# A change to a kernel

A Trainium2 kernel in Tile. Each change is traced through the code before it is run; then its result is given, and at the end why.

## The inputs

From the reference program:

~~~python
D_MODEL = 1024
BATCH = 1
SEQ = 1024
DEPTH = 2
N_MIXERS = 2
N_MLSTM_LAYERS = (DEPTH + 1) // 2
N_CONV_LAYERS = DEPTH // 2
MLSTM_INNER = 2 * D_MODEL
MLSTM_HEADS = 4
MLSTM_HEAD_DIM = MLSTM_INNER // MLSTM_HEADS
QKV_BLOCK = 4
MLSTM_CONV = 4
CHUNK = 64
CONF_KERNEL = 31
D_FF = 2816
FFN_CONV = 3
EPS = 1e-6
kernel_name = "hybrid_mlstm_conformer_convffn_adaln"
_first_inputs = setup_inputs
_narrow_inputs = setup_inputs
~~~

The reference program's inputs, by name, type and shape:

~~~text
x: float32 [1, 1024, 1024]
c: float32 [1, 1024]
ada_w: float32 [2, 1024, 6144]
ada_b: float32 [2, 6144]
norm_mix_g: float32 [2, 1024]
norm_ffn_g: float32 [2, 1024]
final_g: float32 [1024]
mlstm_w_up: float32 [1, 1024, 4096]
mlstm_conv_w: float32 [1, 4, 2048]
mlstm_conv_b: float32 [1, 2048]
mlstm_wq: float32 [1, 512, 4, 4]
mlstm_wk: float32 [1, 512, 4, 4]
mlstm_wv: float32 [1, 512, 4, 4]
mlstm_w_if: float32 [1, 6144, 8]
mlstm_b_if: float32 [1, 8]
mlstm_ln_w: float32 [1, 2048]
mlstm_skip: float32 [1, 2048]
mlstm_w_down: float32 [1, 2048, 1024]
conf_w_pw1: float32 [1, 1024, 2048]
conf_b_pw1: float32 [1, 2048]
conf_dw_w: float32 [1, 31, 1024]
conf_dw_b: float32 [1, 1024]
conf_ln_g: float32 [1, 1024]
conf_ln_b: float32 [1, 1024]
conf_w_pw2: float32 [1, 1024, 1024]
conf_b_pw2: float32 [1, 1024]
ffn_w_up: float32 [2, 1024, 5632]
ffn_conv_w: float32 [2, 3, 5632]
ffn_conv_b: float32 [2, 5632]
ffn_w_down: float32 [2, 2816, 1024]
~~~

## The kernel

This version passes the check below. Parts that the changes do not touch are left out, as marked.

~~~python
from contextlib import ExitStack
from itertools import chain
import concourse.bass as bass
import concourse.tile as tile
from concourse import mybir
from concourse._compat import with_exitstack
F32 = mybir.dt.float32
F32R = mybir.dt.float32r
AF = mybir.ActivationFunctionType
ALU = mybir.AluOpType
PSUM = bass.MemoryType.PSUM
DRAM = bass.MemoryType.DRAM
P = 128
D = 1024
S = 1024
DEPTH = 2
KB = D // P
HS = 512
NHALF = S // HS
INNER = 2048
IB = INNER // P
HEADS = 4
CB = IB // HEADS
DH = INNER // HEADS
NJ = S // P
# ... lines 26 to 31 left out
LINE = 64
BIG = 1.0e30
GUARD_MAX = 1.0e17
PAR = {}
_n = 0
for _name, _w in (
# ... lines 38 to 42 left out
    ("mcb", IB),
    ("lnw", IB),
    ("skip", IB),
    ("fcw", DEPTH * FK * 2 * FB),
    ("fcb", DEPTH * 2 * FB),
# ... lines 48 to 54 left out
    ("wq", IB * 4),
    ("wv", IB * 4),
# ... lines 57 to 65 left out
NCON = _n
# ... lines 67 to 72 left out
def trunk(ctx, tc, a):
    nc = tc.nc
    v, sc, gp, pe = nc.vector, nc.scalar, nc.gpsimd, nc.tensor
    dma = nc.sync.dma_start
    main = ctx.enter_context(tc.tile_pool(name="main", bufs=1))
    hpool = ctx.enter_context(tc.tile_pool(name="hpool", bufs=16))
    wpool = ctx.enter_context(tc.tile_pool(name="wpool", bufs=3))
    tpool = ctx.enter_context(tc.tile_pool(name="tpool", bufs=4))
    psum = ctx.enter_context(tc.tile_pool(name="psum", bufs=8, space=PSUM))
    dpool = ctx.enter_context(tc.tile_pool(name="dpool", bufs=1, space=DRAM))
    def phase(name, bufs=1, side=None):
        return tc.tile_pool(name=name, bufs=bufs, side=side, reuse_waits="tile")
    uid = [0]
    def nm(s):
        uid[0] += 1
        return f"{s}_{uid[0]}"
    def ps(shape=(P, HS)):
        return psum.tile(list(shape), F32, tag="ps", name=nm("ps"), padded_shape=[P, HS])
# ... lines 91 to 97 stand in the diff
        dims = {
            "ada_b": (DEPTH, 48),
            "gmix": (DEPTH, KB),
            "gffn": (DEPTH, KB),
            "mcw": (MK, IB),
            "fcw": (DEPTH, FK, 2 * FB),
            "fcb": (DEPTH, 2 * FB),
# ... lines 105 to 112 left out
        return par[:, o + i : o + i + left]
    ones = main.tile([P, P], F32, name="ones")
    gp.memset(ones, 1.0)
# ... lines 116 to 118 left out
    def open_x(side):
        x_es[0] = ExitStack()
        pool = x_es[0].enter_context(phase(nm("xpool"), side=side))
        x_[0] = pool.tile([P, KB, S], F32, name=nm("x"))
        acc_[0] = pool.tile([P, HS], F32, name=nm("acc"))
    def close_x():
        x_es[0].close()
    mod = main.tile([P, DEPTH, 48], F32, name="mod")
    sclA = main.tile([P, DEPTH, 2, KB], F32, name="sclA")
    ada_ = []
    def raw_tile(pool=wpool, bufs=3):
        return pool.tile([P, 1024], F32, tag="raw", name=nm("raw"), bufs=bufs)
    def ada_product(layer, b):
        crep, take = ada_
        w = take()
        dma(w, a["ada"][layer, b])
        v.scalar_tensor_tensor(w, w, 1.0, crep, ALU.mult, ALU.mult, accum_out=mod[:, layer, b : b + 1])
    def ada_bias(layer, b0, b1):
        o, _ = PAR["ada_b"]
        o += 48 * layer
        m = mod[:, layer, b0:b1]
        v.tensor_tensor(m, m, par[:, o + b0 : o + b1], ALU.add)
    def ada_block(layer, b):
        ada_product(layer, b)
        ada_bias(layer, b, b + 1)
# ... lines 144 to 156 stand in the diff
        v.scalar_tensor_tensor(
            sclA[:, layer, which, k0:k1], mod[:, layer, b + k0 : b + k1], 1.0, g[:, k0:k1], ALU.add, ALU.mult
        )
    def split(raw, out_hi, out_lo, engine=None):
        sc.copy(out_hi, raw)
        (engine or v).tensor_tensor(out_lo, raw, out_hi.bitcast(F32), ALU.subtract)
    def double(pool=wpool, tag="wu", bufs=3):
        return pool.tile([P, 2, 2 * HS], F32R, tag=tag, name=nm(tag), bufs=bufs)
    def load_weight(src, tag="wu", pool=wpool, bufs=3, ahead=30, engine=None, take=None):
        with tc.high_priority(ahead):
# ... lines 167 to 175 left out
            for i in range(2):
                t = take()
                split(r[:, i * n : i * n + n], t[:, 0, :n], t[:, 1, :n], engine)
                w.append(t)
            return w, n // P
    PASS = ((0, 0), (0, 1), (1, 0))
    def proj_k(o, w, acts, k, nk):
        tiles, n = w
        t, c = tiles[k // n], k % n * P
# ... lines 185 to 197 left out
    def inverse_rms(total):
        r = t512()[:, : total.shape[-1]]
        sc.activation(r, total, AF.Sqrt, scale=1.0 / D, bias=epst)
# ... lines 201 to 204 left out
    def htile():
        return operand(hpool)
    HALVES = ((0, HS), (HS, S))
    LAST = ((0, HS), (HS, HS + HS // 2), (HS + HS // 2, S))
    class Norm:
        PARTS = HALVES
        def __init__(self, x, layer, which):
            self.x, self.layer, self.which = x, layer, which
            self.acts = [[], []]
            self.r = [None] * len(self.PARTS)
            self.squared = [0] * len(self.PARTS)
        def affine(self, k):
            layer, which = self.layer, self.which
            b = 24 * which + k
            return sclA[:, layer, which, k : k + 1], mod[:, layer, b : b + 1]
        def square(self, h, k):
            c0, c1 = self.PARTS[h]
            xs = self.x[:, k, c0:c1]
            acc = acc_[0][:, : c1 - c0]
            if k == 0:
                sc.activation(acc, xs, AF.Square)
            else:
                s = t512()[:, : c1 - c0]
                sc.activation(s, xs, AF.Square)
                v.tensor_tensor(acc, acc, s, ALU.add)
            self.squared[h] += 1
        def stats(self, h):
            if self.r[h] is None:
# ... lines 233 to 236 left out
                pe.matmul(o, ones, acc_[0][:, : c1 - c0], start=True, stop=True)
                self.r[h] = inverse_rms(o)
        def apply(self, h, k):
# ... lines 240 to 242 left out
            t = t512()
            v.scalar_tensor_tensor(t, self.x[:, k, h * HS : (h + 1) * HS], A, self.r[h], ALU.mult, ALU.mult)
            hl = htile()
            sc.activation(hl[:, 0], t, AF.Identity, bias=sh)
            v.scalar_tensor_tensor(hl[:, 1], t, sh, hl[:, 0].bitcast(F32), ALU.add, ALU.subtract)
            self.acts[h].append(hl)
    class FfnNorm(Norm):
        def __init__(self, layer):
            super().__init__(x_[0], layer, 1)
            self.spill = dpool.tile([P, KB, S], F32, name=nm("x_d"))
        def plain(self, h, k):
            A, sh = self.affine(k)
            xs = self.x[:, k, h * HS : (h + 1) * HS]
            v.scalar_tensor_tensor(xs, xs, A, self.r[h], ALU.mult, ALU.mult)
            sc.activation(xs, xs, AF.Identity, bias=sh)
            return xs
        def square(self, h, k):
            sl = slice(h * HS, (h + 1) * HS)
            dma(self.spill[:, k, sl], self.x[:, k, sl])
            super().square(h, k)
        def apply(self, h, k):
            xs = self.plain(h, k)
            hl = htile()
# ... lines 266 to 287 stand in the diff
            hl = htile()
            sc.activation(hl[:, 0], xs, AF.Identity, scale=A, bias=sh)
            sc.activation(xs, xs, AF.Identity, scale=A, bias=sh)
            v.tensor_tensor(hl[:, 1], xs, hl[:, 0].bitcast(F32), ALU.subtract)
            self.acts[h].append(hl)
    class FinalNorm(Norm):
        PARTS = LAST
        def __init__(self):
            super().__init__(x_[0], 0, 0)
        def square(self, h, k):
            super().square(h, k)
# ... lines 299 to 301 left out
        def apply(self, h, k):
            c0, c1 = self.PARTS[h]
            xs = self.x[:, k, c0:c1]
            v.tensor_tensor(xs, xs, self.r[h], ALU.mult)
# ... lines 306 to 308 left out
    def follow(make):
        def step(h, m):
            if (h, m) == (0, 0):
                norms.append(make())
# ... lines 313 to 327 left out
    class Ready:
        def __init__(self, make, then):
            self.acts = [[], []]
            self.make, self.then = make, then
# ... lines 332 to 336 left out
    class Weights:
        def __init__(self, srcs):
            self.srcs = list(srcs)
            self.tiles = []
        def load(self, n, **kw):
            while len(self.tiles) < min(n, len(self.srcs)):
                self.tiles.append(load_weight(self.srcs[len(self.tiles)], **kw))
# ... lines 344 to 347 left out
    def up_stream(ws, src, n, lead=3, both=False):
# ... lines 349 to 409 left out
    class Forms:
        LATE = ("s1", "raw1", "raw0")
        def __init__(self, g, val, one, engine=None):
            self.src, self.one, self.engine = (g, val), one, engine
            self.raw = [None, None]
            self.s1_ = None
            self.summed = False
        def load(self, i):
            if self.raw[i] is None:
                self.raw[i] = raw_tile()
                dma(self.raw[i], self.src[i])
            return self.raw[i][:, :HS], self.raw[i][:, HS:]
# ... lines 422 to 431 left out
        def early(self, keep=True):
# ... lines 433 to 451 left out
        def late(self, *what):
# ... lines 453 to 466 left out
    class Seven:
        def __init__(self, forms, right, n):
            self.forms, self.right, self.n = forms, right, n
            self.banks = [None] * 7
            self.done = set()
            self.part = None
# ... lines 473 to 509 left out
    class Operands:
        FORMS = ("b11", "b21", "t1", "t3", "b22", "t2", "t4")
        def __init__(self, p_d, t_d, hx):
            self.p_d, self.t_d, self.hx = p_d, t_d, hx
            self.kept = None
            self.free, self.places, self.right = [], [{}], [None]
        def sums(self, j, g, spare):
            h0, h1 = slice(0, HS), slice(HS, S)
            if j % 2 == 0:
                self.kept = t1, b12 = t512(), t512()
# ... lines 520 to 529 left out
        def take(self):
            pool = self.free.pop(0)
            return operand(pool), pool
        def add(self, n=-1):
            self.places.append({name: [] for name in self.FORMS})
            self.right.append({name: [] for name in self.FORMS})
        def release(self, name):
            self.free += self.places[-2].pop(name)
            right = self.right[-1]
            while len(self.free) >= len(self.FORMS) and len(right["t4"]) < CHUNK // 2:
                self.forms(CHUNK * (len(self.right) - 2) + 2 * len(right["t4"]))
        def forms(self, j):
            b11, b2, t13, t42 = t512(), raw_tile(), self.extra[0](), self.extra[1]()
# ... lines 543 to 545 left out
            dma(t42, self.t_d[j // 2][:, 1])
            halves = lambda t: (t[:, :HS], t[:, HS:])
            (b21, b22), (t1, t3), (t4, t2) = halves(b2), halves(t13), halves(t42)
            for name, src in zip(self.FORMS, (b11, b21, t1, t3, b22, t2, t4)):
                t, place = self.take()
                split(src, t[:, 0], t[:, 1])
# ... lines 552 to 557 stand in the diff
        p_d = [dpool.tile([P, S], F32, name=nm("p_d")) for _ in range(FB)]
        with ExitStack() as es_h:
            hx = es_h.enter_context(phase(nm("hx"), 3 * HALF, side=side))
            t_d = [dpool.tile([P, 2, S], F32, name=nm("t_d")) for _ in range(CHUNK)]
            ops = Operands(p_d, t_d, hx)
            with ExitStack() as es_u:
                ux = es_u.enter_context(phase(nm("ux"), side=side))
                down = ffn_up(layer, normed, p_d, hx, ux, es_u, other, ops)
            open_x(other)
            for k in range(KB):
                dma(x_[0][:, k, :], normed.spill[:, k, :])
            ffn_down(layer, down, p_d, ops, following, other)
    def ffn_up(layer, normed, p_d, hx, ux, es_u, other, ops):
        pairs = {}
        def pair(j, one):
            pairs[j] = Forms(a["fup"][layer, j], a["fup"][layer, FB + j], one)
            pairs[j].early(j >= LEAD)
        LEAD = 3
        for j in range(LEAD):
            pair(j, lambda: operand(hx))
        right = {"b11": normed.acts[0][:HALF], "b21": normed.acts[0][HALF:]}
        seven = [Seven(pairs[j], right, HALF) for j in range(LEAD)]
        u = {}
        def channel(b, pool=ux):
            t = pool.tile([P, S + LINE], F32, tag="u", name=nm("u"), bufs=2 + (pool is ux))
            u[b] = t[:, : FK - 1 + S]
# ... lines 584 to 586 left out
        def evacuate(j, s, q):
# ... lines 588 to 595 left out
            def ready(name, at):
# ... lines 597 to 599 left out
                if name in ("c11", "c12") and {"c11", "c12"} <= s.ready:
                    s.gate = conv(j)
                    sc.activation(s.gate, s.gate, AF.Silu)
# ... lines 603 to 625 left out
        x = normed.x
        at = lambda k, h: x[:, k, h * HS : (h + 1) * HS]
        for name in ("t1", "t3", "b22", "t2", "t4"):
            right[name] = []
        def form(name, src, take):
            t = take()
            split(src, t[:, 0], t[:, 1])
            right[name].append(t)
# ... lines 634 to 638 left out
        low, high = range(HALF), range(HALF, KB)
        for k in low:
            normed.plain(1, k)
# ... lines 642 to 645 left out
        for j in (1, 2):
            pairs[j].first()
            pairs[j].form("s1", pairs[j].s1_)
            if j == 1:
                pairs[0].late("raw1")
        for j in range(LEAD):
            both_of(j, 2)
        for k in high:
            normed.plain(1, k)
        for k in low:
            sub(at(k, 1), at(HALF + k, 1), at(k, 1))
        for k in low:
            form("t3", at(k, 1), near)
        pairs[0].late("raw0")
        pairs[1].late("raw1")
# ... lines 661 to 664 left out
        for k in low:
            sub(at(HALF + k, 1), at(HALF + k, 1), at(k, 0))
        for k in high:
            form("t2", at(k, 1), far)
        for k in high:
            sub(at(k, 0), at(k, 0), at(k, 1))
        for k in high:
            form("t4", at(k, 0), far)
# ... lines 673 to 679 stand in the diff
        def conv(b):
            taps = [pv("fcw", layer, t, b) for t in range(FK)]
            c = rx.tile([P, S], F32, tag="c", name=nm("c"), bufs=2)
            sc.activation(c, body(b), AF.Identity, scale=taps[FK - 1], bias=pv("fcb", layer, b))
            for i in range(FK - 2, -1, -1):
                v.scalar_tensor_tensor(c, u[b][:, i : i + S], taps[i], c, ALU.mult, ALU.add)
            return c
        pairs[1].one = pairs[2].one = more
        pairs[1].late("s2")
        for j, q in ((0, 5), (0, 4), (0, 6), (1, 4), (1, 6), (1, 5), (2, 3), (2, 6), (2, 4), (2, 5)):
            both_of(j, q)
            if (j, q) == (0, 6):
                pairs[2].late("raw1")
            elif (j, q) == (1, 4):
                pairs[1].late("s4")
                pairs[2].late("raw0")
            elif (j, q) == (1, 5):
                pair(LEAD, more)
                pairs[LEAD].load(1)
            elif (j, q) == (2, 6):
                pairs[LEAD].late("s1", "raw1")
        for name in ops.FORMS:
            ops.places[0][name] = [hx if name in ("b22", "t2", "t4") else hpool] * HALF
        ops.add()
        down = None
        for j in range(LEAD, FB):
# ... lines 706 to 715 stand in the diff
                    s.forms.late("raw0")
                evacuate(j, s, q)
                if j + 1 < FB:
                    if q == 1:
                        pair(j + 1, more)
                        pairs[j + 1].load(1)
                    elif q == 6:
                        pairs[j + 1].late("s1", "raw1")
                else:
                    ops.release(PRODUCTS[q][1])
                    if q == 1:
                        down = down_forms(layer, 0, 0, single(wpool, "raw", 3))
                    elif q == 6:
                        down.late("s1", "raw1")
                    elif q == 5:
                        down.late("raw0")
        return down
    def down_forms(layer, c, m, one):
        f = Forms(a["fdownS"][layer, c, m], a["fdownS"][layer, c, m + 1], one)
        f.early()
        f.load(1)
        return f
    def ffn_down(layer, forms, p_d, ops, following, other):
        x = x_[0]
        gate = lambda m: mod[:, layer, 40 + m : 41 + m]
        with phase(nm("dx"), side=other) as dx:
# ... lines 742 to 744 left out
            def last(h):
# ... lines 746 to 750 left out
                acts[h].append(t)
            ws = Weights([a["fdownP"][layer, m] for m in range(KB)])
            place = lambda: ops.take()[0]
            lead = 3
            for c in range(2):
                right = ops.right[-1]
                if c == 0:
                    ops.add()
                s = Seven(forms, right, CHUNK // 2)
# ... lines 760 to 772 left out
                for m in range(0, KB, 2):
# ... lines 774 to 776 left out
                    for n, q in enumerate(ORDER if m else (0, 1, 2, 3, 6, 4, 5)):
# ... lines 778 to 781 left out
                        if m == KB - 2:
                            if c == 0:
                                ops.release(PRODUCTS[q][1])
                            else:
                                ops.free += ops.places[-1].pop(PRODUCTS[q][1])
                        if (m + 2, c) != (KB, 1):
                            if q == 1:
                                forms = down_forms(layer, c + (m + 2) // KB, (m + 2) % KB, one)
                            elif q == 6:
                                forms.late("s1", "raw1")
                            elif q == 5 and m == KB - 2:
                                forms.late("raw0")
                        elif q in (1, 6, 5):
                            ws.load(1 + (1, 6, 5).index(q))
# ... lines 796 to 800 left out
                        if q == 0:
                            k1 = t512()
                            sc.copy(k1, o[0])
# ... lines 804 to 807 left out
                        elif q == 2:
                            k5 = t512()
                            sc.copy(k5, o[2])
                        elif q == 4:
                            v.tensor_tensor(k1, k1, o[4], ALU.add)
                            v.tensor_tensor(k5, k5, k1, ALU.add)
                            residual(k5, gate(m + 1), m + 1, HS)
                            residual(k1, gate(m), m, HS)
                            residual(k1, gate(m + 1), m + 1, 0)
# ... lines 817 to 822 left out
            os = [ps() for _ in range(lead)]
            for k in range(REST):
                for i in range(lead):
                    proj_k(os[i], ws.tiles[i], acts[0], k, REST)
            for h, (c0, c1) in enumerate(LAST if layer == DEPTH - 1 else HALVES):
                for m in range(KB):
                    ws.load(m + 3, take=place)
                    w = ws.tiles[m]
                    at = c0 % HS
                    o = os[m] if not h and m < lead else proj(w, [t[:, :, at : at + c1 - c0] for t in acts[c0 // HS]])
                    residual(o, gate(m), m, c0)
# ... lines 834 to 840 stand in the diff
        v_d = [dpool.tile([NJ, P, DH], F32, name=f"v_d{h}") for h in range(HEADS)]
        rows_d = dpool.tile([2, HEADS, S], F32, name="rows_d")
        if True:
            m4 = keep.tile([P, 2, IB, 4], F32, name="m4")
            biases = keep.tile([P, HEADS, NJ, NJ], F32, name="biases")
            vmean = keep.tile([P, HEADS, NJ], F32, name="vmean")
# ... lines 847 to 853 stand in the diff
                gp.memset(g.bitcast(F32), 0.0)
            grow = k1.tile([16, S], F32, name="grow")
            gtok = k1.tile([P, NJ, 8], F32, name="gtok")
# ... lines 857 to 865 stand in the diff
                wkx = wxt[:, : IB * 16].rearrange("p (j i o) -> p j i o", j=IB, i=4)
                wif = [
                    wxt[:, IB * 16 + n * IB * 32 : IB * 16 + (n + 1) * IB * 32].rearrange(
                        "p (j g o) -> p j g o", j=IB, g=8
                    )
                    for n in range(3)
                ]
                wq = pv("wq").rearrange("p (j o) -> p j o", j=IB)
                wv = pv("wv").rearrange("p (j o) -> p j o", j=IB)
                def fold(out, wsmall, wide, n):
                    b = wsmall.rearrange("p j (u o) -> p j u o", u=1).broadcast_to([P, IB, n, 4])
                    v.tensor_tensor(wide, wide, b, ALU.mult)
                    v.tensor_reduce(out, wide, mybir.AxisListType.X, ALU.add)
                wk4 = mp.tile([P, IB, 4], F32, name="wk4", bufs=1)
                dma(wk4, a["wk"])
                g1 = mp.tile([P, IB, 8], F32, name="g1", bufs=1)
                g1k = mp.tile([P, IB, 8], F32, name="g1k", bufs=1)
                mm = mp.tile([P, IB, 4], F32, name="mm", bufs=1)
# ... lines 884 to 889 left out
                v.tensor_scalar(mm, mm, float(DH) ** -0.5, None, ALU.mult)
                m4r = mp.tile([P, 2, IB, 4], F32R, name="m4r", bufs=1)
# ... lines 892 to 894 left out
            ada_[1] = ada_tiles(k1, 2)
            es_x0.close()
            T1_AT, T1_ENG = IB - 2, v
            with ExitStack() as es_z:
                es_u = ExitStack()
                mp = es_u.enter_context(phase("m1", 2))
                def post(j, u, xc, xr):
                    gs = gst[j % 2]
                    gp.tensor_copy(gs[:, 0:8], g1r[:, 0, j, :].bitcast(F32))
                    gp.tensor_copy(gs[:, 8:16], g1r[:, 1, j, :].bitcast(F32))
                    for h in range(NHALF):
                        sl = slice(h * HS, (h + 1) * HS)
                        og = ps()
                        pe.matmul(og, gs, xr[h][:, 0], start=True, stop=False)
                        pe.matmul(og, gs, xr[h][:, 1], start=False, stop=True)
                        if j == 0:
                            v.tensor_copy(grow[:, sl], og[:16, :])
                        else:
                            v.tensor_tensor(grow[:, sl], og[:16, :], grow[:, sl], ALU.add)
                    bv = mp.tile([P, 160], F32, tag="bv", name=nm("bv"))[:, :137]
                    gp.tensor_tensor(
                        bv[:, 0:128].rearrange("p (n o) -> p n o", o=4),
                        wv[:, j : j + 1, :].broadcast_to([P, 32, 4]),
                        mask4.rearrange("p (n u) -> p n u", u=1).broadcast_to([P, 32, 4]),
                        ALU.mult,
                    )
                    gp.tensor_copy(bv[:, 128:137], g2[:, j, :])
                    vt = mp.tile([P, NJ, P], F32, tag="vt", name=nm("vt"))
                    hd, jj = divmod(j, CB)
                    for J0 in range(0, NJ, 3):
                        n = min(3, NJ - J0)
                        ov = ps()
                        for q in range(n):
                            t0 = MK - 1 + (J0 + q) * P
                            pe.matmul(
                                ov[:, q * 137 : (q + 1) * 137], u[:, t0 : t0 + P], bv, start=True, stop=True
                            )
                        o3 = ov[:, : n * 137].rearrange("p (q c) -> p q c", c=137)
                        sc.copy(vt[:, J0 : J0 + n, :], o3[:, :, 0:128])
                        gt = gtok[:, J0 : J0 + n, :]
                        if j == 0:
                            v.tensor_copy(gt, o3[:, :, 128:136])
                        else:
                            v.tensor_tensor(gt, gt, o3[:, :, 128:136], ALU.add)
                        vm = vmean[:, hd, J0 : J0 + n]
                        o1 = o3[:, :, 136:137].rearrange("p q u -> p (q u)")
                        if jj == 0:
                            v.tensor_copy(vm, o1)
                        else:
                            v.tensor_tensor(vm, vm, o1, ALU.add)
                    dma(v_d[hd][:, :, jj * P : (jj + 1) * P].rearrange("j s c -> s j c"), vt)
                B = normed.acts
                right = {}
                def form(name, p, q, take, engine):
                    right[name] = []
                    for x, y in zip(right[p], right[q]):
                        t = take()
                        d, lo = t512(), t[:, 1]
                        v.tensor_tensor(d, x[:, 0].bitcast(F32), y[:, 0].bitcast(F32), ALU.subtract)
                        engine.tensor_tensor(lo, x[:, 1].bitcast(F32), y[:, 1].bitcast(F32), ALU.subtract)
                        v.tensor_tensor(d, d, lo.bitcast(F32), ALU.add)
# ... lines 956 to 961 stand in the diff
                    sc.copy(us[i][:, MK - 1 + h * HS : MK - 1 + (h + 1) * HS], o)
                    if h == NHALF - 1:
                        u = us[i]
                        xc = xcs[i] = mp.tile([P, S], F32, tag="xc", name=nm("xc"))
                        sc.activation(xc, u[:, MK - 1 :], AF.Identity, scale=pv("mcw", MK - 1, i), bias=pv("mcb", i))
# ... lines 967 to 979 stand in the diff
                            form("t1", "b12", "b11", lambda: operand(zt), T1_ENG)
                        if i == IB - 1:
                            break
                pairs, outs = {}, {}
                def pair(j):
                    pairs[j] = Forms(a["mup"][IB + j], a["mup"][IB + KB + j], z1)
                    pairs[j].early()
                def step(j, q, multiply=True):
# ... lines 988 to 990 left out
                    def tile(n, tag):
                        def get():
                            if (j, n) not in outs:
                                outs[j, n] = zp.tile([P, S], F32, tag=tag, name=nm(tag))
                            return outs[j, n]
                        return get
                    top, bottom = tile(0, "zg"), tile(1, "zv")
                    def ready(name, at):
                        n, h = int(name[1]) - 1, int(name[2]) - 1
                        t = (top, bottom)[n]()
                        sc.activation(t[:, h * HS : (h + 1) * HS], at, AF.Silu)
# ... lines 1002 to 1006 left out
                z1 = single(wpool, "raw", 3)
                for j in both:
                    pair(j)
                pairs[0].late("raw0")
                seven = {j: Seven(pairs[j], right, HALF) for j in both}
# ... lines 1012 to 1018 stand in the diff
                zp = es_z.enter_context(phase("z", 2, side="right"))
                for j in both:
                    step(j, 0, False)
                def gates():
                    v.tensor_scalar(vmean, vmean, -1.0 / DH, None, ALU.mult)
                    og = ps()
                    for J in range(NJ):
                        pe.matmul(
                            og[:, J * 8 : (J + 1) * 8],
                            grow[:, J * P : (J + 1) * P],
                            sel16[:16, :8],
# ... lines 1030 to 1057 left out
                    v.tensor_tensor(tmp, tmp, y, ALU.mult)
                    v.tensor_tensor(lg, lg, tmp, ALU.add)
                    v.scalar_tensor_tensor(lg, f, 0.0, lg, ALU.min, ALU.subtract)
                    v.tensor_tensor_scan(g, ones[:R, :], lg, 0.0, ALU.mult, ALU.add)
# ... lines 1062 to 1066 left out
                    row = gpool.tile([1, 2, HEADS, NJ], F32, name="grow2", bufs=1)
# ... lines 1068 to 1095 left out
                    for d in range(1, NJ):
# ... lines 1097 to 1100 left out
                        v.tensor_tensor(dst, src, row[:, 0, :, d - 1 : NJ - 1], ALU.add)
                    yield
                    ok = ps()
                    pe.matmul(
                        ok[:, : HEADS * NJ * NJ],
                        ones[:1, :],
# ... lines 1107 to 1124 left out
                pairs[0].late("s1", "raw1")
                step(0, 2)
                step(0, 5)
                pairs[1].late("s1", "raw1")
# ... lines 1129 to 1132 left out
                form("t4", "b21", "t2", htile, gp)
                step(0, 4)
                pairs[1].late("raw0")
                for q in (6, 4, 5):
                    if q == 6:
                        step(0, 6)
                    step(1, q)
                    if q == 6:
                        pair(2)
                        pairs[2].load(1)
                    elif q == 4:
                        pairs[2].late("s1", "raw1")
# ... lines 1145 to 1153 stand in the diff
                            pair(j + 1)
                            pairs[j + 1].load(1)
                        elif q == 6 and j + 1 < KB:
                            pairs[j + 1].late("s1", "raw1")
                        if q == 2:
                            next(gate_steps, None)
                scale_of(0, 1, 0, KB)
            es1.close()
            with phase("m2", 2) as mp, phase("m2w", 2) as wp:
                spilled = (hn_d, xc_d, sz_d)
                early = {}
                def tail(n):
                    early[n, 0] = gated(n, 0, spilled, htile())
                    early[n, 1] = gated(n, 1, spilled, htile())
                finish = attention(mp, wp, xc_d, v_d, hn_d, rows_d, m4, biases, vmean, tail)
                def ready(h, k):
                    return early[k, h] if (k, h) in early else gated(k, h, spilled, htile())
                ws = Weights(a["mdown"][m] for m in range(KB))
                ws.load(1, tag="vr", pool=mp, bufs=3)
                stream = up_stream(ws, Ready(ready, finish), KB, 3)
                stream = chain([next(stream)], stream)
        return stream, spilled
    def attention(mp, wp, xc_d, v_d, hn_d, rows_d, m4, biases, vmean, tail):
# ... lines 1177 to 1179 left out
        def load_keys(hd):
            xr, ms = [], []
            for cc in range(CB):
                j = hd * CB + cc
                m = mp.tile([P, 2, P], F32R, tag="ms", name=nm("ms"), bufs=4)
                for i in range(2):
                    gp.tensor_tensor(
# ... lines 1187 to 1189 left out
                        ALU.mult,
                    )
                ms.append(m)
                r = raw_tile()
                dma(r, xc_d[j])
                ts = [htile() for _ in range(NHALF)]
                for h, t in enumerate(ts):
                    split(r[:, h * HS : (h + 1) * HS], t[:, 0], t[:, 1])
                xr.append(ts)
            heads[hd] = [xr, ms, None]
# ... lines 1200 to 1213 left out
        def queries(hd, hf):
            xr, ms, _ = heads[hd]
# ... lines 1216 to 1239 left out
        def scores(hd, hf, I):
            xr = heads[hd][0]
# ... lines 1242 to 1267 left out
            if I == 0:
                un["acc"] = wp.tile([P, HS], F32, tag="acc", name=nm("acc"))
                gp.tensor_copy(un["acc"], w)
            else:
                acc = un["acc"][:, vlo:]
# ... lines 1273 to 1320 left out
        LAG = 2
# ... lines 1322 to 1326 left out
        for n in range(len(items) + LAG):
# ... lines 1328 to 1339 left out
            if n >= LAG:
                hd, hf, I = items[n - LAG]
# ... lines 1342 to 1349 left out
    def gated(j, h, spilled, t):
        hn_d, xc_d, sz_d = spilled
        sl = slice(h * HS, (h + 1) * HS)
        r = raw_tile()
        hn, xc = r[:, :HS], r[:, HS:]
        sz = t512()
        dma(hn, hn_d[j][:, sl])
        dma(xc, xc_d[j][:, sl])
        dma(sz, sz_d[j][:, sl])
        sc.activation(xc, xc, AF.Identity, scale=pv("skip", j))
        v.scalar_tensor_tensor(hn, hn, pv("lnw", j), xc, ALU.mult, ALU.add)
        v.tensor_tensor(hn, hn, sz, ALU.mult)
        split(hn, t[:, 0], t[:, 1])
        return t
    def mlstm_down(stream, spilled, following):
        L = 0
        x = x_[0]
# ... lines 1367 to 1383 stand in the diff
            for h in range(NHALF):
                for m in range(KB):
                    o = proj(load_weight(a["mdown"][KB + m]), g[h])
                    residual(o, gate(m), m, h * HS)
# ... lines 1388 to 1395 stand in the diff
        tail = [b for h in range(NHALF) for j in range(TAIL, KB) for b in (j, KB + j)]
        ws = Weights([a["pw1"][b] for b in order + tail] + [a["pw2"][m] for h in range(NHALF) for m in range(KB)])
        stream = up_stream(ws, normed, len(order), 2)
        stream = chain([next(stream)], stream)
        x_d = dpool.tile([P, KB, S], F32, name="x_d")
        for k in range(KB):
            dma(x_d[:, k, :], x_[0][:, k, :])
        close_x()
        es_y = ExitStack()
        yp = es_y.enter_context(phase("cy", side="right"))
        ys = [yp.tile([P, S], F32, name=f"cy{j}") for j in range(KB)]
        gb2 = yp.tile([P, LINE], F32, name="gb2")[:, :KB]
        scale = [yp.tile([P, HS], F32, name=f"csc{h}") for h in range(NHALF)]
        v.tensor_tensor(gb2, mod[:, L, 16:24], pv("bpw2"), ALU.mult)
        s8 = [[], []]
        def layer_norm(h):
            at = [ys[j][:, h * HS : (h + 1) * HS] for j in range(KB)]
            om = ps()
            for j in range(KB):
                pe.matmul(om, ones, at[j], start=j == 0, stop=j == KB - 1)
            for j in range(KB):
                v.scalar_tensor_tensor(at[j], om, -1.0 / D, at[j], ALU.mult, ALU.add)
            yield
            ov = ps()
            for j in range(KB):
                t = t512()
                sc.activation(t, at[j], AF.Square)
                pe.matmul(ov, ones, t, start=j == 0, stop=j == KB - 1)
            yield
            r = scale[h]
            sc.activation(r, ov, AF.Sqrt, scale=1.0 / D, bias=epst)
            v.reciprocal(r, r)
            yield
            for j in range(KB):
                t = t512()
                v.scalar_tensor_tensor(t, at[j], pv("clng")[:, j : j + 1], r, ALU.mult, ALU.mult)
                sc.activation(t, t, AF.Silu, bias=pv("clnb")[:, j : j + 1])
                s8[h].append(htile())
                split(t, s8[h][j][:, 0], s8[h][j][:, 1])
                yield
        def steps(g, n):
            for _ in range(n):
                next(g, None)
        cp_es = ExitStack()
        cp = cp_es.enter_context(phase("conf", 2))
        dwb4 = cp.tile([P, LINE], F32, name="dwb4", bufs=1)[:, :32]
        dma(dwb4, a["dwb4"])
        phases, us, bands_ = {}, {}, {}
# ... lines 1444 to 1471 left out
        def glu(j, h, o, og):
# ... lines 1473 to 1476 left out
            else:
                if h == 0:
                    us[j] = cp.tile([P, S + LINE], F32, tag="cu", name=nm("cu"), bufs=4)
# ... lines 1480 to 1511 left out
        def filler(n):
            while n and slow:
# ... lines 1514 to 1516 left out
                except StopIteration:
                    slow.pop(0)
        os = {}
        for i, h, o in stream:
            b = order[i]
            os[b, h] = o
            if b >= KB:
                j = b - KB
                glu(j, h, os.pop((j, h)), os.pop((b, h)))
                if h:
                    slow.append(conv_dve(j, 0, S if j < WIDE else HS))
            filler(RATE)
        normed_at = lambda h, b: (ws.get(len(order) + 2 * (KB - TAIL) * h + b), normed.acts[h])
        ready = []
        first = layer_norm(0)
        for h in range(NHALF):
            for j in range(TAIL, KB):
# ... lines 1534 to 1536 left out
                if h and j > TAIL:
                    steps(first, (1, 1, 2)[j - TAIL - 1])
                og = proj(*normed_at(h, n + 1))
                while ready:
                    ready.pop(0)()
# ... lines 1542 to 1544 left out
                if h and j == TAIL:
                    filler(-1)
                    slow += [conv_dve(i, HS, S) for i in range(WIDE, ON_PE)]
                elif h:
                    steps(first, (1, 2, 2)[j - TAIL - 1])
                ready.append(lambda j=j, h=h: conv_pe(j, h))
        steps(first, KB)
        lead = 3
        n0 = len(order) + len(tail)
        ws.load(n0 + lead)
        os = [ps() for _ in range(lead)]
        for k in range(KB):
            for i in range(lead):
                proj_k(os[i], ws.tiles[n0 + i], s8[0], k, KB)
        filler(-1)
# ... lines 1560 to 1565 stand in the diff
            dma(x[:, k, :], x_d[:, k, :])
        steps(second, 1)
        for k in range(KB):
            sc.activation(x[:, k, :], x[:, k, :], AF.Identity, bias=gb2[:, k : k + 1])
        for h in range(NHALF):
            for m in range(KB):
                w = ws.get(n0 + h * KB + m)
# ... lines 1573 to 1603 stand in the diff
    ffn(0, norms[-1], follow(lambda: Norm(x_[0], 1, 0)), "left", "right")
    conformer(norms[-1], follow(lambda: FfnNorm(1)))
    ffn(1, norms[-1], follow(FinalNorm), "right", "left")
    final = norms[-1]
    final.stats(len(LAST) - 1)
    for k in range(KB):
        final.apply(len(LAST) - 1, k)
    close_x()
def layout(inp):
# ... lines 1613 to 1620 left out
    def small(w):
        return w.reshape(IB, P, 4).transpose(1, 0, 2).reshape(P, IB * 4)
# ... lines 1623 to 1643 left out
    par = np.concatenate([parts[k] for k in PAR], axis=1)
    con = np.zeros((P, NCON), np.float32)
    o = CON["ident"][0]
    con[:, o : o + P] = np.eye(P)
    o = CON["posmask"][0]
    con[:, o : o + P] = np.tril(np.full((P, P), BIG), -1)
    o = CON["mask4"][0]
    con[:, o : o + 32] = np.arange(P)[:, None] // 4 == np.arange(32)[None]
    sel16 = np.zeros((P, 48), np.float32)
# ... lines 1653 to 1703 left out
~~~

## The check

Each version is built for the chip and then run in the instruction-level simulator with its race detector on. The run must end, and the outputs must be finite and agree with the reference within bounds. A version can fail by a data race, a semaphore race, a deadlock, NaN or inf, wrong values, a read of memory that it has not written, or a refusal by the build. The simulator fills memory that was never written with NaN and refuses most reads of bytes that still belong to an earlier tile. Tile gives a tile its slot at its first write; tiles of one tag take their slots in the order in which the code first writes them, while other ready work may be reordered; a deadlock over slots is found when the kernel is built.

## Change 1, to the kernel above

~~~diff
--- before.py
+++ after.py
@@ -91,7 +91,6 @@
     def t512(dt=F32, tag="t512"):
         return tpool.tile([P, HS], dt, tag=tag, name=nm(tag))
     par = main.tile([P, NPAR], F32, name="par")
-    dma(par, a["par"])
     def pv(name, *idx):
         o, w = PAR[name]
         i = 0
@@ -144,13 +143,15 @@
     def ada_tiles(pool, bufs):
         return lambda: pool.tile([P, D], F32, tag="ada", name=nm("ada"), bufs=bufs)
     blocks_left = [[(0, b) for b in range(16, 48)], [(1, b) for b in range(48)]]
-    def adas(layer, n):
-        some = blocks_left[layer][:n]
-        del blocks_left[layer][:n]
-        for l, b in some:
-            ada_product(l, b)
-        if some:
-            ada_bias(layer, some[0][1], some[-1][1] + 1)
+    def adas(n):
+        for layer in range(DEPTH):
+            some = blocks_left[layer][:n]
+            del blocks_left[layer][:n]
+            n -= len(some)
+            for l, b in some:
+                ada_product(l, b)
+            if some:
+                ada_bias(layer, some[0][1], some[-1][1] + 1)
     def scale_of(layer, which, k0, k1):
         g = pv("gmix" if which == 0 else "gffn", layer)
         b = 24 * which + 8
@@ -266,22 +267,53 @@
             split(xs, hl[:, 0], hl[:, 1])
             self.acts[h].append(hl)
     class FirstNorm(Norm):
+        EARLY = 2
+        def fetch(self, n):
+            for k in range(len(self.rows), n):
+                tiles = []
+                for b in (KB + k, k):
+                    w = ada_[1]()
+                    dma(w, a["ada"][0, b])
+                    tiles.append((w, b))
+                self.rows.append(tiles)
+        def row(self, k):
+            self.fetch(k + 1)
+            if k < self.known:
+                return
+            self.known = k + 1
+            for w, b in self.rows[k]:
+                v.scalar_tensor_tensor(w, w, 1.0, ada_[0], ALU.mult, ALU.mult, accum_out=mod[:, 0, b : b + 1])
+                ada_bias(0, b, b + 1)
+            scale_of(0, 0, k, k + 1)
+        def __init__(self, *args):
+            super().__init__(*args)
+            self.rows, self.known = [], 0
         def stats(self, h):
             sl = slice(h * HS, (h + 1) * HS)
             if h:
                 for k in range(0, KB, 2):
                     dma(self.x[:, k : k + 2, sl], a["x"][:, k : k + 2, sl])
             o = ps()
-            for k in range(KB):
-                s = t512()
-                sc.activation(s, self.x[:, k, sl], AF.Square)
-                pe.matmul(o, ones, s, start=k == 0, stop=k == KB - 1)
+            if h:
+                for k in range(KB):
+                    s = t512()
+                    sc.activation(s, self.x[:, k, sl], AF.Square)
+                    pe.matmul(o, ones, s, start=k == 0, stop=k == KB - 1)
+            else:
+                acc = t512()
+                sc.activation(acc, self.x[:, 0, sl], AF.Square)
+                for k in range(1, KB):
+                    s = t512()
+                    sc.activation(s, self.x[:, k, sl], AF.Square)
+                    v.tensor_tensor(acc, acc, s, ALU.add)
+                pe.matmul(o, ones, acc, start=True, stop=True)
+                with tc.high_priority(400):
+                    for k in range(self.EARLY):
+                        self.row(k)
             self.r[h] = inverse_rms(o)
         def apply(self, h, k):
-            if h == 0:
-                ada_block(0, 8 + k)
-                ada_block(0, k)
-                scale_of(0, 0, k, k + 1)
+            self.row(k)
+            self.fetch(min(KB, k + 3))
             A, sh = self.affine(k)
             xs = self.x[:, k, h * HS : (h + 1) * HS]
             v.tensor_tensor(xs, xs, self.r[h], ALU.mult)
@@ -552,6 +584,7 @@
                 self.right[-1][name].append(t)
                 self.places[-1][name].append(place)
     HALF = KB // 2
+    LATER = 16
     CHUNK = 8
     REST = FB - 2 * CHUNK
     def ffn(layer, normed, following, side, other):
@@ -673,7 +706,7 @@
         close_x()
         rx = es_u.enter_context(phase(nm("rx"), side=other))
         ops.extra = [lambda t=t: rx.tile([P, 1024], F32, tag=t, name=nm(t)) for t in ("ra", "rb")]
-        if blocks_left[1]:
+        if layer == 0:
             ada_[:] = ops.extra[0](), ops.extra[1]
             dma(ada_[0], crep_d)
         more = single(rx, "w1", 1)
@@ -706,10 +739,10 @@
             s = Seven(pairs.pop(j), right, HALF)
             s.ready = set()
             if j < FB - 1:
-                adas(1, 2 if j < 5 else 1)
-                if layer == 0 and not blocks_left[1]:
-                    scale_of(1, 0, 0, KB)
-                    scale_of(1, 1, 0, KB)
+                if layer == 0 and j > LEAD and len(blocks_left[1]) > LATER:
+                    adas(1)
+                    if len(blocks_left[1]) == LATER:
+                        scale_of(1, 0, 0, KB)
             for n, q in enumerate(ORDER):
                 s.product(q)
                 if n == 0 and s.forms.s1_ is not None and not hasattr(s.forms, "s2"):
@@ -834,7 +867,7 @@
                     following(h, m)
                     if not h and m >= 1 and len(acts[1]) < REST:
                         last(1)
-    def mlstm(normed, x0, keep, k1, es1, es_x0, xp):
+    def mlstm(normed, x0, keep, k1, es1, es_x0, xp, con):
         xc_d = [dpool.tile([P, S], F32, name=f"xc_d{j}") for j in range(IB)]
         sz_d = [dpool.tile([P, S], F32, name=f"sz_d{j}") for j in range(IB)]
         hn_d = [dpool.tile([P, S], F32, name=f"hn_d{j}") for j in range(IB)]
@@ -847,7 +880,6 @@
             mask4 = cv("mask4")
             g2 = k1.tile([P, IB, 9], F32, name="g2")
             sel16 = k1.tile([P, 48], F32, name="sel16")
-            dma(sel16, a["sel16"])
             g1r = k1.tile([P, 2, IB, 8], F32R, name="g1r")
             gst = [k1.tile([P, P], F32R, name=f"gst{i}") for i in range(2)]
             for g in gst:
@@ -857,9 +889,16 @@
             lead = 3
             ws = Weights([a["mup"][j] for j in range(IB)])
             ws.load(1, tag="wux", pool=xp, bufs=1, ahead=0)
+            normed.fetch(1)
+            dma(par, a["par"])
+            dma(sel16, a["sel16"])
+            dma(con, a["con"])
+            ws.load(2, ahead=0)
+            normed.fetch(2)
             ws.load(lead, ahead=0)
             stream = up_stream(ws, normed, IB, lead, True)
             stream = chain([next(stream)], stream)
+            dma(crep_d, crep)
             with phase("m0", 1) as mp:
                 wxt = mp.tile([P, IB * 4 * 4 + 3 * IB * 8 * 4], F32, name="wxt")
                 dma(wxt, a["wx"])
@@ -956,6 +995,7 @@
                         split(d, t[:, 0], t[:, 1])
                         right[name].append(t)
                 us, xcs, xrs = {}, {}, {}
+                LAG = 2
                 for i, h, o in stream:
                     if h == 0:
                         us[i] = conv_tile(mp, MK)
@@ -967,13 +1007,14 @@
                         for t in range(MK - 2, -1, -1):
                             v.scalar_tensor_tensor(xc, u[:, t : t + S], pv("mcw", t, i), xc, ALU.mult, ALU.add)
                         sc.activation(xc, xc, AF.Silu)
-                        xr = mp.tile([P, 2, S], F32R, tag="xr", name=nm("xr"), bufs=2)
+                        xr = mp.tile([P, 2, S], F32R, tag="xr", name=nm("xr"), bufs=3)
                         split(xc, xr[:, 0], xr[:, 1])
                         xrs[i] = [xr[:, :, h * HS : (h + 1) * HS] for h in range(NHALF)]
                         dma(xc_d[i], xcs[i])
-                        adas(0, 1)
-                        if i:
-                            post(i - 1, us.pop(i - 1), xcs.pop(i - 1), xrs.pop(i - 1))
+                        if i >= 3:
+                            adas(1)
+                        if i >= LAG:
+                            post(i - LAG, *(t.pop(i - LAG) for t in (us, xcs, xrs)))
                         if i == T1_AT:
                             right.update(b11=B[0][:HALF], b21=B[0][HALF:], b12=B[1][:HALF], b22=B[1][HALF:])
                             zt = es_z.enter_context(phase("zt", HALF, side="right"))
@@ -1012,7 +1053,8 @@
                 for j in both:
                     seven[j].ready = set()
                     seven[j].product(0)
-                post(IB - 1, us.pop(IB - 1), xcs.pop(IB - 1), xrs.pop(IB - 1))
+                for j in range(IB - LAG, IB):
+                    post(j, *(t.pop(j) for t in (us, xcs, xrs)))
                 es_u.close()
                 tp = es_z.enter_context(phase("z3", 2 * HALF))
                 gpool = es_z.enter_context(phase("m1g", 1))
@@ -1145,9 +1187,9 @@
                 for j in range(2, KB):
                     s = seven[j] = Seven(pairs[j], right, HALF)
                     s.ready = set()
-                    adas(0, 3)
                     for n, q in enumerate(ORDER):
                         step(j, q)
+                        adas(n < 7 - (j > 5))
                         if n == 0:
                             pairs[j].late("raw0")
                         if q == 1 and j + 1 < KB:
@@ -1367,17 +1409,14 @@
         gate = lambda m: mod[:, L, 16 + m : 17 + m]
         for k in range(KB):
             dma(x[:, k, :], a["x"][:, k, :])
-        with phase("m3", 13) as mp:
+        with phase("m3", KB + HALF) as mp:
             g = [[], []]
-            crep = mp.tile([P, D], F32, name="crep1", bufs=1)
-            dma(crep, crep_d)
-            ada_[:] = crep, ada_tiles(mp, 1)
             def gate_next(h):
-                t = mp.tile([P, 2, HS], F32R, tag="go", name=nm("go"))
+                late = h and len(g[h]) >= HALF
+                t = htile() if late else mp.tile([P, 2, HS], F32R, tag="go", name=nm("go"))
                 g[h].append(gated(KB + len(g[h]), h, spilled, t))
             for i, h, o in stream:
                 residual(o, gate(i), i, h * HS)
-                adas(1, 1)
                 if h and i:
                     gate_next(0)
             gate_next(0)
@@ -1388,8 +1427,6 @@
                     following(h, m)
                     if not h:
                         gate_next(1)
-                    if m < KB - 2:
-                        adas(1, 1)
     def conformer(normed, following):
         L = 1
         order = [b for j in range(TAIL) for b in (j, KB + j)]
@@ -1560,6 +1597,10 @@
         ready.pop()()
         cp_es.close()
         open_x("left")
+        ca = es_y.enter_context(phase("ca", side="right"))
+        crep = ca.tile([P, D], F32, name="crep1")
+        dma(crep, crep_d)
+        ada_[:] = crep, ada_tiles(ca, 2)
         x = x_[0]
         second = layer_norm(1)
         for k in range(KB):
@@ -1573,31 +1614,32 @@
                 o = os[m] if not h and m < lead else proj(w, s8[h])
                 residual(o, mod[:, L, 16 + m : 17 + m], m, h * HS)
                 following(h, m)
-                if not h and m >= lead:
-                    steps(second, (1, 1, 2, 3, 3)[m - lead])
+                if not h:
+                    if m >= lead:
+                        steps(second, (1, 1, 2, 3, 3)[m - lead])
+                    adas(2)
+        scale_of(1, 1, 0, KB)
         es_y.close()
     es0, es1 = ExitStack(), ExitStack()
     mkeep = es0.enter_context(phase("mkeep"))
     mk1 = es1.enter_context(phase("mk1"))
     con = mkeep.tile([P, NCON], F32, name="con")
-    dma(con, a["con"])
     def cv(name):
         o, w = CON[name]
         return con[:, o : o + w]
     ident = cv("ident")
     crep = mk1.tile([P, D], F32, name="crep")
-    dma(crep, a["crep"])
-    sc.activation(crep, crep, AF.Silu)
     es_x0 = ExitStack()
     xp = es_x0.enter_context(phase("x0"))
     x0 = xp.tile([P, KB, S], F32, name="x0")
-    crep_d = dpool.tile([P, D], F32, name="crep_d")
-    dma(crep_d, crep)
-    ada_[:] = crep, ada_tiles(xp, 5)
     for k in range(0, KB, 2):
         dma(x0[:, k : k + 2, :HS], a["x"][:, k : k + 2, :HS])
+    dma(crep, a["crep"])
+    sc.activation(crep, crep, AF.Silu)
+    crep_d = dpool.tile([P, D], F32, name="crep_d")
+    ada_[:] = crep, ada_tiles(xp, 5)
     normed = FirstNorm(x0, 0, 0)
-    stream, spilled = mlstm(normed, x0, mkeep, mk1, es1, es_x0, xp)
+    stream, spilled = mlstm(normed, x0, mkeep, mk1, es1, es_x0, xp, con)
     es0.close()
     open_x("right")
     mlstm_down(stream, spilled, follow(lambda: FfnNorm(0)))
~~~

### Trace

1. Hunks in diff order.
 - `par`: load moved from `trunk` into `mlstm`.
 - `adas(n)`: walks both layers' block lists; touches `mod` and tag `ada`.
 - `FirstNorm`: new `fetch`/`row`; `stats(0)` sums squares in a `t512` tile before one matmul.
 - `LATER = 16`.
 - `ffn_up`: `ada_` refilled for layer 0 only.
 - `ffn_up` loop: one block per `j`, then `scale_of(1, 0, ...)`; the `scale_of(1, 1, ...)` call is removed.
 - `mlstm`: takes `con`; loads of `par`, `sel16`, `con` and the store of `crep_d` are moved.
 - `LAG = 2`, `xr` at bufs 3, `adas(1)` from i = 3, two trailing `post` calls.
 - `step` loop: `adas(n < 7 - (j > 5))`.
 - `mlstm_down`: pool m3 has 12 buffers instead of 13, no `crep1`, late gates use `htile()`.
 - `conformer`: pool `ca` with `crep` and two `ada` tiles, `adas(2)` in half 0, `scale_of(1, 1, 0, KB)` after the loops.
 - Trunk tail: loads reordered.

2. Is `par` or `con` read before its load? `dma(par, a["par"])`, `dma(sel16, ...)` and `dma(con, ...)` are traced before `stream = chain([next(stream)], stream)`. That `next` is what first runs `stats` and `row`, whose `ada_bias` and `scale_of` read `par`. Before it, `ws.load(1, ...)` and `normed.fetch(1)` only load weights and `ada` rows. `cv("mask4")` and `ident` only take slices. Among the printed lines, each read follows its write.

3. Can the five `ada` slots lock up? `fetch(1)` and `fetch(2)` take four. `stats(0)` then consumes rows 0 and 1. `apply(0, 0)` calls `fetch(3)`, whose two tiles need the fifth slot and the one released by row 0's first product, which is already traced. A middle trip, k = 4, asks for row 6 with row 5 held: two held plus two new, and row 4's products are earlier in the code. At k = 5, `min(KB, 8)` fetches row 7, and later trips fetch nothing. For h = 1, `if k < self.known: return` ends `row`. This closes.

4. Squares in `stats(0)`: `acc` holds one of four `t512` slots, and each `s` is released by the add that follows. The matmul frees `acc` by its read, and `inverse_rms` then takes a slot. The seven `s` tiles cycle through three slots. No circular wait.

5. `LAG = 2` and `us`. At i = 2 the live `u` tiles are 0, 1 and 2, because `post(0)` reads `us[0]` only after `us[2]` is filled. Pool m1 has 2 by default; the body of `conv_tile` and any bufs it passes are left out. If it has two slots, the first write of `us[2]` waits for `post(0)`. `post(0)` needs `us[0]`, `xr[0]`, `g1r`, `g2` and banks, among others, but not `us[2]`, and other ready work may be moved ahead of the blocked write. Its bank tiles come after o(2,0), o(2,1), o(3,0) and o(3,1), four of eight banks. So even two slots do not force a cycle from the printed lines. `xr` has three buffers for i-2, i-1 and i. `post` never reads its `xc` argument, so two `xc` slots are enough.

6. The last posts: `for j in range(IB - LAG, IB)` runs 14 and 15. The loop itself posts 0 to 13 at i = 2 to 15. All 16 are done once, so `grow`, `gtok` and `vmean` are complete.

7. Block counts. `blocks_left` holds 32 for layer 0 and 48 for layer 1. The stream loop does i = 3..15, 13 blocks. The `step` loop, over seven products, does 7 for each j = 2..5 and 6 for each j = 6, 7: 28 + 12 = 40. The total of 53 finishes layer 0's 32 and takes 21 of layer 1, leaving 27. In `ffn_up` with layer 0, j = 4..14 does 11 and leaves 16, where `len(blocks_left[1]) == LATER` fires `scale_of(1, 0, 0, KB)`. FB is 22, so j reaches 20 and there is room. In `conformer`, `adas(2)` over m = 0..7 does the last 16, blocks 32..47. The counts agree.

8. Are layer 0's values ready in time? Its gate 16..23 is read in `mlstm_down`, after all 32 blocks. `scale_of(0, 1, 0, KB)` still follows the step loop. Layer 1's blocks 0..31 cover the mixer's shift, scale and gate and the FFN's shift (24..31). Only the FFN scale (32..39) and gate (40..47) remain for `conformer`.

9. Who writes `sclA[:, 1, 1, :]` before its first read? The old writer in `ffn_up` is removed. The only printed one left is `scale_of(1, 1, 0, KB)`, at the indent of `for h in range(NHALF):`, so it is traced after both halves, just before `es_y.close()`. The reader is `FfnNorm(1)`, made by `follow(lambda: FfnNorm(1))`. Its `apply` calls `plain`, which takes `A, sh = self.affine(k)` and multiplies by `A`, that is `sclA[:, 1, 1, k : k + 1]`.

10. When does `apply(0, k)` run? The body of `follow` is partly left out, but its effect is fixed by its consumers. `ffn(1, norms[-1], ...)` follows `conformer` at once. `ffn` goes straight to `ffn_up`, where `right = {"b11": normed.acts[0][:HALF], "b21": normed.acts[0][HALF:]}` copies slices of `acts[0]`, with no printed `apply` before it. The list must be full by then. In `conformer` only `following(h, m)` can fill it, since after the loops stand just `scale_of` and `es_y.close()`. The final norm agrees: after `ffn(1, ...)` only the last part gets explicit `stats` and `apply`, so earlier parts are applied inside `following`.

11. Statistics of half 0 need all eight squares, so the applies fall at (0, 7) at the earliest and otherwise in the h = 1 trips. All of them precede `scale_of(1, 1, 0, KB)` in the trace. Could Tile order the late write first? It tracks the accesses in code order, so the later write becomes a write-after-read and waits for the reads. The reads therefore see bytes nobody wrote.

12. What do those bytes hold? `sclA` is a `main` tile with bufs 1, allocated once and already partly written by the other scales, so its slot exists and belongs to no earlier tile. The [1, 1] part was never written, so it is NaN filled. `v.scalar_tensor_tensor(xs, xs, A, self.r[h], ALU.mult, ALU.mult)` multiplies `x` by NaN, and the Identity and split carry it to the operands of the second FFN.

13. The remaining places. m3's `go` tiles number KB for half 0 plus HALF early ones of half 1, 12, and the late ones use `htile()`. Pool m3 loses a `go` buffer, the 4 KiB `crep1` and an `ada` tile. `ca` adds 4 KiB plus two 4 KiB tiles beside `cy` after `cp` closes; the total there cannot be formed. `dma(crep_d, crep)` is traced before every read of `crep_d`.

14. Weighing. Steps 5 and 13 leave only possibilities. Step 11 is certain on every schedule: FFN norm 1's scale is used before it is written. The first sign expected is NaN out of that multiply, since the tile itself is live and the unwritten part is NaN filled. An uninitialised-read report is the near alternative.

Verdict before the run: it produces NaN or inf (chance of passing: 4 in 100).

### Result

The version read memory that it had not written, or went out of bounds.

~~~text
RuntimeError: Attempt to read data for sbuf tensor sclA_78 (id: 10) accessed memory that's uninitialized
~~~

## Trying a fix

Steps 9 to 11 found this fault. The `sclA_78` of the message is the tile `sclA`: its part [:, 1, 1, :] is read by `FfnNorm(1)` during `conformer`, while `scale_of(1, 1, 0, KB)` stands after both halves. Its inputs, blocks 32..39, are complete after m = 3 of half 0.

~~~diff
--- before.py
+++ after.py
@@ -1619,5 +1619,6 @@
                         steps(second, (1, 1, 2, 3, 3)[m - lead])
                     adas(2)
-        scale_of(1, 1, 0, KB)
+                    if m == HALF - 1:
+                        scale_of(1, 1, 0, KB)
         es_y.close()
     es0, es1 = ExitStack(), ExitStack()
~~~

Each `adas(2)` takes two blocks, so m = 0..3 finish 32..39, exactly the slice of `mod` that `scale_of(1, 1, 0, KB)` reads. The write then precedes `following(0, 7)`, the earliest point at which an apply can occur. The shift blocks 24..31 are already done, and the gate blocks 40..47 follow by m = 7. No tile or space is added. The remaining risk is a fault in the second FFN that the stop hid, which looks small. Chance of passing: 93 in 100.

The patched version passed the check.

The run confirms that the read of `sclA[:, 1, 1, :]` now follows its write and that nothing else fails the check; the patched version was not run on a chip. The patch cures the fault, adds no wait beyond the one the data need, and gives up no part of the change. That the reads fall within `conformer`, and not before `following(0, 7)`, rests on the left-out body of `follow`. The printed lines show no other place to mend.

## Why change 1 failed

The removed `scale_of(1, 1, 0, KB)` in `ffn_up` used to write this scale during layer 0's FFN, before `conformer` began; that protected the read in the passing kernel.

The deciding rule, that a version can fail by a read of memory that it has not written, comes from the description of the check and from the message; the order of the two accesses comes from the code.

The results on a chip would be affected too: the code multiplies `x` by whatever those bytes hold. That was not run.

The trace in hindsight. The cause was right, but the first symptom was not. Steps 9 to 11 decided it.

Step 12 was not borne out in "multiplies `x` by NaN": the simulator refused the read, so no product was reported. Step 14 is false in "The first sign expected is NaN": the first sign was the uninitialised-read error, which it had named only as the near alternative.

The counts of steps 3, 7 and 13 recompute correctly: 13 + 40 = 53, 27 left, 11 more, then 16.

Steps 2, 5 and 10 leaned on the left-out bodies of `up_stream`, `conv_tile` and `follow`. The patched version settles the slot doubt of step 5 and the space doubt of step 13 for the build and simulator.

To carry over. When a change postpones the computation of a per-layer scale, find the consumer called from inside the same loop, here through `following`, and check that the write is traced before that consumer's first read, not merely before the function ends.
